# A change to a kernel

A Trainium2 kernel in Tile. Each change is traced through the code before it is run; then its result is given, and at the end why.

## The inputs

From the reference program:

~~~python
D_MODEL = 1024
BATCH = 1
SEQ = 256
DEPTH = 1
HEAD_DIM = 64
MIX_WIDTH = D_MODEL
NSA_HEADS = MIX_WIDTH // 2 // HEAD_DIM
NSA_KV_HEADS = 2
SWA_HEADS = MIX_WIDTH // 2 // HEAD_DIM
SWA_KV_HEADS = 2
CMP_BLOCK = 32
CMP_STRIDE = 16
CMP_HIDDEN = 256
SEL_BLOCK = 64
SEL_TOPK = 16
SEL_Q_CHUNK = 64
NSA_WINDOW = 512
SWA_WINDOW = 128
BAND_BLOCK = 128
N_NSA_BRANCHES = 3
D_FF = 2816
NORM_EPS = 1e-6
NEG_INF = -1e30
FORCE_SCORE = 1e9
ATTN_SCALE = HEAD_DIM ** -0.5
PROJ_SPLITS = (NSA_HEADS * HEAD_DIM, 2 * N_NSA_BRANCHES * NSA_KV_HEADS * HEAD_DIM, N_NSA_BRANCHES * NSA_HEADS, SWA_HEADS * HEAD_DIM, 2 * SWA_KV_HEADS * HEAD_DIM)
PROJ_WIDTH = sum(PROJ_SPLITS)
DEPTH_2 = 2
CHUNK = 64
MEM_LEN = 256
QBLOCK = 128
EPS = 1e-6
DIFF_HEADS = 4
DIFF_DK = 64
DIFF_DV = 2 * DIFF_DK
DIFF_SCALE = DIFF_DK ** -0.5
MLA_HEADS = 4
MLA_NOPE = 128
MLA_ROPE = 64
MLA_DV = 128
MLA_Q_LORA = 256
MLA_KV_LORA = 128
MLA_SCALE = (MLA_NOPE + MLA_ROPE) ** -0.5
ROPE_BASE = 10000.0
SB_DH = 64
def setup_inputs(seed=0):
    out = dict(first_inputs(seed))
    for name, value in second_inputs(seed + 1).items():
        if name != "x":
            out[name + "_2"] = value
    return out
def setup_inputs(seed=0):
    import zlib
    import numpy as np
    out = dict(_drawn_inputs(seed))
    spreads = {}
    factors = {'cmp_k_pos': 3.981,
     'cmp_k_b1': 8.0,
     'cmp_v_b1': 6.001,
     'swa_sinks': 2.835,
     'ev_norm_2': 3.238,
     'diff_lq1_2': 8.0,
     'diff_subln_2': 5.095,
     'mla_g_cq_2': 8.0,
     'mla_g_ckv_2': 8.0,
     'od_norm_2': 6.057,
     'xa_norm_2': 8.0,
     'xa_mem_norm_2': 8.0,
     'final_norm_2': 2.856}
    for name, (base, spread) in spreads.items():
        noise = np.random.default_rng([zlib.crc32(name.encode()), seed]).standard_normal(out[name].shape)
        drawn = base * np.exp(spread * noise) if base else spread * noise
        out[name] = jnp.asarray(drawn.astype(out[name].dtype))
    for name, factor in factors.items():
        out[name] = (out[name] * factor).astype(out[name].dtype)
    return out
~~~

## The kernel

This version passes the check below. Parts that the changes do not touch are left out, as marked.

~~~python
import math
from contextlib import ExitStack
import numpy as np
import concourse.bass as bass
import concourse.tile as tile
from concourse import mybir
F32 = mybir.dt.float32
F32R = mybir.dt.float32r
AF = mybir.ActivationFunctionType
OP = mybir.AluOpType
AX = mybir.AxisListType
P = 128
D = 1024
T = 256
KD = D // P
NEG = -1e30
LAMBDA_INIT = 0.8 - 0.6 * math.exp(-0.3 * 0)
def _consts():
    p = np.arange(P)[:, None]
# ... lines 20 to 28 stand in the diff
            q = tt * P + p
            s = np.arange((tt + 1) * P)[None, :]
            out.append(np.where(ok(q, s), val(q, s), NEG))
        return np.concatenate(out, 1)
    cols["dcausal"] = table(lambda q, s: -(q - s) * 1.0, lambda q, s: s <= q)
    cols["dband"] = table(lambda q, s: -(q - s) * 1.0, lambda q, s: (s <= q) & (q - s < 128))[:, P:]
    cols["ddiff"] = table(lambda q, s: -np.abs(q - s) * 1.0, lambda q, s: s // 64 <= q // 64)
    cols["dmla"] = table(lambda q, s: 0.0 * (q + s), lambda q, s: s // 64 <= q // 64)
    e = 16 * np.arange(15)[None, :] + 31
    cmp_ = [np.where(tt * P + p - e >= 0, -(tt * P + p - e) * 1.0, NEG) for tt in range(2)]
    cols["dcmp"] = np.concatenate(cmp_, 1)
    cols["cmpok"] = (p >= 31) * 1.0
    diag = np.where(p < k, 0.0, NEG)
    cols["sbmask"] = np.concatenate([diag, np.zeros((P, P)), diag], 1)
    half = 32
    inv = np.float32(10000.0) ** (-np.arange(half, dtype=np.float32) / np.float32(half))
    cs, sn = [], []
    for tt in range(2):
# ... lines 47 to 53 left out
    off, parts, at = {}, [], 0
# ... lines 55 to 59 left out
_CONST, _OFF = _consts()
ALL = slice(None)
# ... lines 62 to 72 left out
class Slabs:
    def __init__(self, nc, pools, plan):
        self.nc, self.pools, self.plan = nc, pools, plan
        self.used = self.loaded = self.queued = self.oldest = 0
        self.raw, self.parts, self.pieces = {}, {}, []
        self.record = []
    def load(self, upto):
        while self.loaded < min(upto, len(self.plan)):
            srcs, na, nb, _ = self.plan[self.loaded]
            t = self.pools[0].tile([P, 2048], F32, tag="raw", name=f"raw{self.loaded}")
            v = t[:, :na * nb].rearrange("p (a b) -> p a b", a=na)
            for at, src in srcs:
                self.nc.sync.dma_start(v[at], src)
            self.raw[self.loaded] = v
            self.loaded += 1
    def queue(self, upto):
        while self.queued < min(upto, len(self.plan)):
            i = self.queued
            _, na, nb, perm = self.plan[i]
            n = na * nb
            def start(i=i, na=na, n=n):
                hi = self.pools[1].tile([P, 2048], F32R, tag="hi", name=f"hi{i}")
                lo = self.pools[2].tile([P, 2048], F32R, tag="lo", name=f"lo{i}")
                self.parts[i] = tuple(t[:, :n].rearrange("p (a b) -> p a b", a=na) for t in (hi, lo))
            def piece(i, pick_o, pick_i):
                hv, lv = self.parts[i]
                rv = self.raw[i]
                self.nc.scalar.copy(pick_o(hv), pick_i(rv))
                self.nc.vector.tensor_sub(pick_o(lv), pick_i(rv), pick_o(hv).bitcast(F32))
            if perm is None:
                step = max(1, 1024 // nb)
                picks = [((lambda v, s=s: v[:, s:min(na, s + step)]),) * 2 for s in range(0, na, step)]
            else:
                picks = perm
            for j, (po, pi) in enumerate(picks):
                def run(i=i, j=j, po=po, pi=pi, start=start):
                    if j == 0:
                        start()
                    piece(i, po, pi)
                self.pieces.append((i, run))
            self.queued += 1
    def tick(self, n=1):
# ... lines 115 to 120 stand in the diff
        self.oldest = max(self.oldest, i + 1)
    def get(self, srcs, na, nb, perm=None, hold=0):
        if self.plan is None:
            self.record.append((srcs, na, nb, perm))
            return _Null(), _Null()
        i = self.used
        self.load(i + 3)
        self.queue(i + 1)
        while self.pieces and self.pieces[0][0] <= i:
            self.pieces.pop(0)[1]()
        self.oldest = i - hold
        self.raw.pop(i)
        self.load(i + 4)
        self.queue(i + 3)
        self.used += 1
        return self.parts.pop(i)
def body(tc: tile.TileContext, a: dict, out: bass.AP):
    plan = Slabs(None, None, None)
    program(_Null(), a, _Null(), plan, _Null())
    with ExitStack() as ctx:
        pools = [ctx.enter_context(tc.tile_pool(name=n, bufs=3)) for n in ("wraw", "whi", "wlo")]
# ... lines 142 to 145 left out
def flat(v):
    return v.rearrange("p a b -> p (a b)")
def two(v):
    return v.rearrange("p (c t) -> p c t", c=2)
def program(tc, a, out, W, nc):
    ctx = ExitStack()
    cp = ctx.enter_context(tc.tile_pool(name="cp", bufs=1))
    xp = ctx.enter_context(tc.tile_pool(name="xp", bufs=1))
    rp = ctx.enter_context(tc.tile_pool(name="rp", bufs=1))
# ... lines 155 to 157 left out
    pac = ctx.enter_context(tc.tile_pool(name="pac", bufs=1, space=bass.MemoryType.PSUM))
    mm = nc.tensor.matmul
# ... lines 160 to 163 left out
    def mm_bank():
        return pmm.tile([P, 512], F32, tag="mm", name=nm("mm"))
    def acc_bank(i):
        return pac.tile([P, 512], F32, tag=f"acc{i}", name=nm("acc"))
    def small(n, tag="sm"):
        return sp.tile([P, n], F32, tag=f"{tag}{n}", name=nm("sm"))
# ... lines 170 to 177 left out
    h = xp.tile([P, KD, T], F32, tag="h", name="h")
    hpair = h.rearrange("p (b j) t -> p j b t", j=4)
    ct = cp.tile([P, _CONST.shape[1]], F32, name="ct")
    def C(name):
        o, n = _OFF[name]
        return ct[:, o:o + n]
# ... lines 184 to 196 stand in the diff
        nc.gpsimd.dma_start(small_in[name], src)
    def fm(o, wh, wl, xt, k, first, last):
        xh, xl = xt
        mm(o, wh, xh[:, k, :], start=first, stop=False)
        mm(o, wh, xl[:, k, :], start=False, stop=False)
        mm(o, wl, xh[:, k, :], start=False, stop=last)
    def tm(o, wh, wl, xt, k, tt, first, last):
        xh, xl = xt
        s = slice(tt * P, (tt + 1) * P)
        mm(o, xh[:, k, s], wh, start=first, stop=False)
        mm(o, xh[:, k, s], wl, start=False, stop=False)
        mm(o, xl[:, k, s], wh, start=False, stop=last)
    KO = (0, 4, 1, 5, 2, 6, 3, 7)
    def cols_slab(w, c0, n, k0=0, k1=KD, perm=None, hold=0):
        return W.get([(ALL, wview(w)[:, k0:k1, c0:c0 + n])], k1 - k0, n, perm, hold)
    def rows_slab(w, i, n=D, hold=0):
        return W.get([(ALL, wview(w)[:, 2 * i:2 * i + 2, :])], 2, n, None, hold)
    def fm_unit(o, sl, c, xt, ks=range(KD)):
        for j, k in enumerate(ks):
            hv, lv = sl[0] if len(sl) == 1 else sl[k // 4]
# ... lines 217 to 225 left out
    def fm_pair_first(b, sl, xt):
        open_bank(b)
        hv, lv = sl
        k_outer([lambda k, f, l, c=c: fm(b[:, c * T:(c + 1) * T], hv[:, k, c * P:(c + 1) * P],
                                         lv[:, k, c * P:(c + 1) * P], xt, k, False, l and c == 1) for c in range(2)])
    def split_to(hi, lo, src, scale=None):
# ... lines 232 to 243 left out
    def rsqrt_col(src, n, m, y=None):
        v, hv, t = small(m, "v"), small(m, "hv"), small(m, "t")
        y = small(m, "y") if y is None else y
        nc.vector.tensor_scalar(v, src, 1.0 / n, 1e-6, op0=OP.mult, op1=OP.add)
        nc.vector.tensor_scalar(hv, v, 0.5, None, op0=OP.mult)
        yi = y.bitcast(mybir.dt.int32)
        nc.vector.tensor_scalar(yi, v.bitcast(mybir.dt.int32), 1, None, op0=OP.arith_shift_right)
        nc.vector.tensor_scalar(yi, yi, -1.0, float(0x5F3759DF - 0x80000000), op0=OP.mult, op1=OP.add)
        for _ in range(3):
            nc.vector.tensor_mul(t, y, y)
            nc.vector.tensor_mul(t, t, hv)
            nc.vector.scalar_tensor_tensor(y, t, 1.5, y, op0=OP.subtract, op1=OP.mult)
        return y
    def square_sums(views):
        s = rp.tile([P, 2, T], F32, tag="sq", name=nm("sqa"))
        for i, v in enumerate(views):
            if i == 0:
                nc.scalar.activation(s, v, AF.Square)
            else:
                q = rp.tile([P, 2, T], F32, tag="sp", name=nm("sqq"))
                nc.scalar.activation(q, v, AF.Square)
                nc.vector.tensor_add(flat(s), flat(s), flat(q))
        r = rp.tile([P, T], F32, tag="sra", name=nm("srm"))
        nc.vector.tensor_add(r, s[:, 0, :], s[:, 1, :])
        return r
    def col_sums(s, b, c0=0):
        for tt in range(2):
            mm(b[:, c0 + tt:c0 + tt + 1], s[:, tt * P:(tt + 1) * P], C("ones")[:, 0:1], start=True, stop=True)
    def diag(r):
        dg = rp.tile([P, T], F32, tag="dg", name=nm("dg"))
        for tt in range(2):
            nc.vector.tensor_scalar(dg[:, tt * P:(tt + 1) * P], ident, r[:, tt:tt + 1], None, op0=OP.mult)
        return dg
    def row_form(dg, b, tag="rb"):
        mm(b[:, :T], C("ones"), dg, start=True, stop=True)
        rb = rp.tile([P, T], F32, tag=tag, name=nm(tag))
        nc.scalar.copy(rb, b[:, :T])
        return rb
    def col(tag="rc"):
        return rp.tile([P, 2], F32, tag=tag, name=nm(tag), bufs=2)
    class X:
        def __init__(self, xt, first, second, n1=3, n2=5):
            self.xt, self.first, self.second, self.n1, self.n2 = xt, first, second, n1, n2
            self.n, self.rc, self.rb, self.wait = 0, None, None, []
        def done(self, f=None):
            self.n += 1
            if f is not None:
                self.wait.append(f)
# ... lines 292 to 301 left out
    class NextX:
        def __init__(self, gi, scale=1.0):
            self.gi, self.scale, self.xt, self.sq = gi, scale, None, None
        def gain(self, k):
            return gcol(self.gi, k)
        def squares(self, j):
            if self.sq is None:
                self.sq = xp.tile([P, KD, T], F32, tag="ol", name=nm("sq"))
            nc.scalar.activation(self.sq[:, 2 * j:2 * j + 2, :], hpair[:, j], AF.Square)
# ... lines 311 to 332 stand in the diff
            nc.vector.tensor_add(s[:, 0:4, :], s[:, 0:4, :], s[:, 4:8, :])
            nc.vector.tensor_add(s[:, 0:2, :], s[:, 0:2, :], s[:, 2:4, :])
            r = rp.tile([P, T], F32, tag=tag, name=nm(tag))
            nc.vector.tensor_add(r, s[:, 0, :], s[:, 1, :])
            return r
        def finish(self):
            W.tick(2)
            s = self.total(self.sq, "sra")
            b = acc_bank(0)
            def first():
                col_sums(s, b)
                r = rsqrt_col(b[:, 0:2], D, 2, col())
                x.dg = diag(r)
                return r
            x = X(self.xt, first, lambda: row_form(x.dg, b))
            return x
    class NextBlockX(NextX):
        def gain(self, k):
            return gg[:, k:k + 1]
        def squares(self, j):
            super().squares(j)
            if j == 0:
                self.sb = xp.tile([P, KD, T], F32, tag="oh", name="sb")
            for i in range(2):
                k = j + 4 * i
                nc.scalar.activation(self.sb[:, k, :], h[:, k, :], AF.Square, scale=gcol(G_FIN, k))
        def finish(self):
            W.tick(2)
            s1, s2 = self.total(self.sq, "sra"), self.total(self.sb, "srb")
# ... lines 362 to 375 left out
            def second():
                r = row_form(x.dg, b)
                rb1 = row_form(diag(r1s[0]), acc_bank(1), "rb1")
# ... lines 379 to 385 left out
    def ffn(fp, x, w_in, w_out, n_ff, swiglu, nxt, side=(), token_major=False):
        xt = x.xt
        ng = n_ff // 256
        accs, ready = [], []
        side = list(side)
        def out_chunks(q, i, slab):
            hv, lv = slab
            ah, al = ready[i]
            last = i == ng - 1
            for c in (q, q + 4):
                o = accs[q][:, (c // 4) * T:(c // 4 + 1) * T]
                cs = slice(c * P, (c + 1) * P)
# ... lines 398 to 418 left out
        def out_tokens(i):
            if not accs:
                accs.extend(acc_bank(j) for j in range(4))
            act = ready[i]
            hv, lv = rows_slab(w_out, i)
            for tt in range(2):
                for hf in range(2):
                    for j in range(2):
                        cs = slice(hf * 512, (hf + 1) * 512)
                        tm(accs[tt * 2 + hf], hv[:, j, cs], lv[:, j, cs], act, j, tt, i == 0 and j == 0,
                           i == ng - 1 and j == 1)
# ... lines 430 to 435 stand in the diff
            nc.vector.tensor_mul(s, s, over2(x.rb))
        def act(s, b):
            v = fp.tile([P, 2, T], F32, tag="fv", name=nm("fv"))
            if swiglu:
                nc.vector.tensor_mul(flat(v), b, flat(s))
            else:
                nc.vector.tensor_mul(s, two(b), over2(x.rb))
                nc.vector.scalar_tensor_tensor(v, s, 0.0, s, op0=OP.max, op1=OP.mult)
            ah = fp.tile([P, 2, T], F32R, tag="ah", name=nm("ah"), bufs=4)
            al = fp.tile([P, 2, T], F32R, tag="al", name=nm("al"), bufs=4)
            split_to(flat(ah), flat(al), flat(v))
# ... lines 447 to 449 left out
        for i in range(ng):
            s = fp.tile([P, 2, T], F32, tag="fs", name=nm("fs"))
            for part in range(2 if swiglu else 1):
                sl = cols_slab(w_in, part * n_ff + i * 256, 256)
                b = mm_bank()
                f = gate_act if swiglu and part == 0 else act
                if i == part == 0:
                    fm_pair_first(b, sl, xt)
                    x.done()
                    x.done(lambda s=s, b=b, f=f: f(s, b))
                    continue
                for c in range(2):
                    fm_unit(b[:, c * T:(c + 1) * T], [sl], c, xt)
                    x.done((lambda s=s, b=b, f=f: f(s, b)) if c else None)
            if i >= 1 and side:
# ... lines 465 to 473 stand in the diff
            self.slabs, self.index, self.banks, self.at = [], [], [], [0] * 8
        def slab(self, i):
            while len(self.slabs) <= i:
                n = len(self.slabs)
                if self.rows is None:
                    self.slabs.append(cols_slab(self.w, n * 256, 256, hold=n == 1))
                else:
                    self.slabs.append(W.get(self.rows(self.w, n * 256, 256), KD, 256, hold=n == 1))
                self.index.append(W.last())
            return self.slabs[i]
        def ahead(self, c, upto):
            if not self.banks:
                self.banks = [acc_bank(j) for j in range(4)]
            hv, lv = self.slab(c // 2)
            o = self.banks[c % 4][:, (c // 4) * T:(c // 4 + 1) * T]
            cs = slice((c % 2) * P, (c % 2 + 1) * P)
            for k in range(self.at[c], upto):
                fm(o, hv[:, k, cs], lv[:, k, cs], self.ot, k, k == 0, k == KD - 1)
            self.at[c] = upto
        def run(self, nxt):
            for c in range(KD):
                self.ahead(c, KD)
                if c % 2:
                    W.read(self.index[c // 2])
                if c < 7:
                    W.tick(2 if c == 1 else 1)
                if c >= 4:
                    nxt.bank(c - 4, self.banks[c - 4], late=True)
# ... lines 502 to 510 stand in the diff
                    nc.tensor.transpose(b[:, c * T + tt * P:c * T + (tt + 1) * P],
                                        src[:, tt, k * P:(k + 1) * P], ident)
            done(i, b)
    def mem_tokens():
        m = xp.tile([P, 2, D], F32, tag="oh", name="mtok")
# ... lines 516 to 537 stand in the diff
            split_to(xt[0][:, k, :], xt[1][:, k, :], mT[:, k, :], gcol((G_MEM0, G_MEM1)[l], k))
        memx[l] = (kvp.tile([P, KD, T], F32, tag="kT", name=nm("kT")),
                   kvp.tile([P, 2, D], F32, tag="vv", name=nm("vv")), xt)
    def mem_part(l, i):
        r, rb = memr
        kT, v, xt = memx[l]
        sl = cols_slab(a["xa_wkv_2"][l], i * 256, 256)
        b = mm_bank()
# ... lines 546 to 559 left out
    COLS = (slice(0, P), slice(P, 384))
    def softmax_neg(dst, ps, tab, scale, mneg, init=1e30):
        nc.vector.tensor_tensor_reduce(dst, ps, tab, scale, init, OP.add, OP.min, mneg)
    def expn(p, s, mneg, ssum):
        nc.scalar.activation(p, s, AF.Exp, bias=mneg, scale=-1.0, accum_out=ssum)
    def transposed(pool, blocks, bank, bufs=5):
# ... lines 566 to 588 left out
    def mixer(ap1, x, nxt):
        xt = x.xt
        w = a["w_mix_in"][0]
        cs_ = ExitStack()
        kall = ap1.tile([P, 528], F32, tag="kall", name="kall")
        qa = ap1.tile([P, 4, T], F32, tag="qa", name="qa")
        qb = ap1.tile([P, 4, T], F32, tag="qb", name="qb")
        vt = ap1.tile([P, 2, 408], F32, tag="vt", name="vt")
        gate = ap1.tile([P, 2, 24], F32, tag="gate", name="gate")
        vc = ap1.tile([15, 128], F32, tag="vc", name="vc")
        kvb = ap1.tile([P, 2, 256], F32, tag="kvb", name="kvb")
        kbT = ap1.tile([P, T], F32, tag="kbT", name="kbT")
        cq = cs_.enter_context(tc.tile_pool(name="cq", bufs=1))
        nc.gpsimd.memset(kall[:, 15:16], 0.0)
        flats = {}
        def q_slab(c0, i):
# ... lines 605 to 607 left out
            src = [((ALL, ALL, slice(g * P, (g + 1) * P)), wview(w)[:, :, c0 + g * T + i * P:c0 + g * T + (i + 1) * P])
                   for g in range(2)]
            return [W.get(src, KD, 256, qperm)]
        def halves(c0, n):
            return [cols_slab(w, c0, n, 4 * i, 4 * i + 4, hold=i) for i in range(2)]
        def flat_part(b, nme):
            rb = x.rb
# ... lines 615 to 621 left out
            fl = cq.tile([P, 16, 2, 15], F32, tag="flat", name=nm("flat"))
# ... lines 623 to 627 left out
            fh = cq.tile([P, 16, 30], F32R, tag=f"fh{nme}", name=f"fh{nme}")
            fo = cq.tile([P, 16, 30], F32R, tag=f"fl{nme}", name=f"fl{nme}")
# ... lines 630 to 634 left out
        sl = halves(512, 384)
        bs = [mm_bank() for _ in range(3)]
        def first(c):
            def f(k, start, stop):
                hv, lv = sl[k // 4]
                cs = slice(c * P, (c + 1) * P)
                fm(bs[c][:, :T], hv[:, k % 4, cs], lv[:, k % 4, cs], xt, k, start, stop)
            return f
        k_outer([first(c) for c in range(3)])
        x.done(lambda: flat_part(bs[0], "k"))
        x.done(lambda: flat_part(bs[1], "v"))
        x.done(lambda: nc.vector.tensor_mul(kall[:, 16:272], bs[2][:, :T], x.rb))
        def q_pair(q, c0, i):
            sl, b = q_slab(c0, i), mm_bank()
            for c in range(2):
                o = b[:, c * T:(c + 1) * T]
                fm_unit(o, sl, c, xt)
                x.done((lambda: [q_part(q, 2 * i + e, b[:, e * T:(e + 1) * T]) for e in range(2)]) if c else None)
# ... lines 653 to 703 stand in the diff
            nc.scalar.activation(u, u, AF.Exp, scale=-2.0 * math.sqrt(2.0 / math.pi))
# ... lines 705 to 743 stand in the diff
        st = {}
        def nsa_cols(tt):
            n = (tt + 1) * P
            return (slice(0, 15), slice(16, 16 + n), slice(272, 272 + n))
        def score(m):
            c, g = divmod(m % 8, 2)
            hd = g * 4 + c
            sl = -(2.0 ** -(hd + 1))
            gs = slice(g * 64, (g + 1) * 64)
            if m < 8:
                pps, sus = [], []
                for tt in range(2):
# ... lines 756 to 767 left out
                    cols = nsa_cols(tt)
# ... lines 769 to 789 left out
        def norm(m):
            if m < 8:
                pps, sus, hd = st[m]
                for tt in range(2):
                    pp, cf = pps[tt], small(3, "cf")
                    nc.vector.reciprocal(cf, sus[tt])
                    nc.vector.tensor_mul(cf, cf, gate[:, tt, hd * 3:hd * 3 + 3])
                    for j, cs in enumerate(nsa_cols(tt)):
                        nc.vector.tensor_scalar(pp[:, cs], pp[:, cs], cf[:, j:j + 1], None, op0=OP.mult)
            else:
                pp, su, es = st[m]
                cf = small(2, "cf")
                nc.vector.tensor_add(cf, su, es)
                nc.vector.reciprocal(cf, cf)
                for tt in range(2):
                    nc.vector.tensor_scalar(pp[:, COLS[tt]], pp[:, COLS[tt]], cf[:, tt:tt + 1], None, op0=OP.mult)
        tb_ = [0]
        def tr_bank():
            tb_[0] += 1
            return acc_bank(1 + tb_[0] % 3) if tb_[0] < 24 else mm_bank()
        def turn(m):
            if m < 8:
                (p0, p1), _, _ = st[m]
                r = []
                pc = pl.tile([15, T], F32, tag="pc", name=nm("pc"), bufs=2)
                for c0, tt in ((16, 0), (272, 1)):
                    b = tr_bank()
                    nc.tensor.transpose(b[:15, 384:512], (p0, p1)[tt][:, 0:15], ident)
                    r.append(transposed(pl, [p0[:, c0:c0 + P], p1[:, c0:c0 + P], p1[:, c0 + P:c0 + T]], b))
                    nc.scalar.copy(pc[:, tt * P:(tt + 1) * P], b[:15, 384:512])
# ... lines 820 to 823 left out
        def pv(m):
# ... lines 825 to 827 left out
            if m < 8:
                o = acc_bank(0)
                pts = [st.pop(m - 1), st.pop(m)]
                for step in range(5):
                    for g in range(2):
# ... lines 833 to 837 left out
                        elif step == 1:
                            mm(o[gs, P:T], vt[:, 1, v0:v0 + 64], ps[:, T:384], start=False, stop=False)
                        elif step == 2:
                            mm(o[gs, :T], vt[:, 0, 256 + v0:320 + v0], pw[:, 0:T], start=False, stop=False)
                        elif step == 3:
                            mm(o[gs, P:T], vt[:, 1, 256 + v0:320 + v0], pw[:, T:384], start=False, stop=False)
                        else:
                            mm(o[gs, :T], vc[:, v0:v0 + 64], pc, start=False, stop=True)
            else:
                o = mm_bank()
# ... lines 848 to 856 stand in the diff
        r = []
        for half in range(2):
            for g in range(2):
                r0 = half * 512 + g * 256
                r.append(((slice(g * 64, (g + 1) * 64), slice(half * 4, half * 4 + 4)),
                          w[r0:r0 + 256, c0:c0 + n].rearrange("(c d) n -> d c n", d=64)))
        return r
    @phase(ap1=1, pl=2)
    def even(ap1, pl, x, nxt):
        xt = x.xt
# ... lines 867 to 878 left out
        def halves(c0, n):
            return [cols_slab(w, c0, n, 4 * i, 4 * i + 4, hold=i) for i in range(2)]
        sl = halves(1536, 448)
# ... lines 882 to 886 left out
        css, ss = [], small(4, "ss")
        def latent_out():
            for tt in range(2):
                cs = pl.tile([P, 512], F32, tag="cs", name=nm("cs"))
                nc.scalar.activation(cs[:, :448], lat[tt][:, :448], AF.Copy, scale=x.rc[:, tt:tt + 1])
                j = pl.tile([P, 384], F32, tag="pT", name=nm("junk"), bufs=3)
                nc.scalar.activation(j[:, 0:256], cs[:, 0:256], AF.Square, scale=1.0 / 16.0,
                                     accum_out=ss[:, 2 * tt:2 * tt + 1])
                nc.scalar.activation(j[:, 256:384], cs[:, 256:384], AF.Square, scale=128.0 ** -0.5,
                                     accum_out=ss[:, 2 * tt + 1:2 * tt + 2])
                css.append(cs)
        def latent():
            r = rsqrt_col(ss, 1, 4)
            for tt in range(2):
                cs = css[tt]
# ... lines 902 to 940 left out
        rc = x.rc
# ... lines 942 to 967 left out
            mq = xp.tile([P, KD, T], F32, tag="xh", name="mq")
            mv = xp.tile([P, KD, T], F32, tag="xl", name="mv")
# ... lines 970 to 988 left out
                t1 = pl.tile([P, 512], F32, tag="cs", name=nm("r1"))[:, :256].rearrange("p (h e) -> p h e", h=4)
# ... lines 990 to 1116 left out
        plan = {0: lambda: v_unit(0), 1: lambda: v_unit(1), 2: q_up, 3: lambda: (q_rot(), kv_up()),
                7: sub_norm, 8: sub_T,
                9: lambda: [op.ahead(c, 4) for c in range(2)], 10: lambda: [op.ahead(c, 5) for c in range(4)]}
# ... lines 1120 to 1123 left out
        xt = x.xt
# ... lines 1125 to 1178 left out
        plan = {0: lambda: proj(3), 4: lambda: [op.ahead(c, 2) for c in range(4)],
                5: lambda: [op.ahead(c, 4) for c in range(4)], 6: lambda: [op.ahead(c, 6) for c in range(4)]}
# ... lines 1181 to 1183 left out
    def odd(ap8, pl, x, nxt):
        xt = x.xt
# ... lines 1186 to 1203 left out
        def v_part(i):
# ... lines 1205 to 1210 left out
            for tt in range(2):
                nc.scalar.activation(v[:, tt, i * T:(i + 1) * T], b[:, tt * T:(tt + 1) * T], AF.Copy,
                                     scale=x.rc[:, tt:tt + 1])
# ... lines 1214 to 1246 left out
        nc.scalar.preload_act_table_set("natural_log_exp_and_others")
        qk_part(1, 0)
        qk_part(1, 1)
        plan = {0: lambda: v_part(0), 1: lambda: (v_part(1), qk_part(2, 0), qk_part(2, 1)),
                2: lambda: v_part(2), 3: lambda: (qk_part(3, 0), qk_part(3, 1)), 4: lambda: v_part(3),
                7: lambda: [op.ahead(c, 6) for c in range(2)], 8: lambda: [op.ahead(c, 6) for c in range(2, 4)]}
        order = {}
# ... lines 1254 to 1270 stand in the diff
        load_small(f"w2{nme}", [P, 2, 64], a[f"cmp_{nme}_w2"][0].rearrange("(k p) n -> p k n", p=P))
    load_small("nsink", [P, 8], a["swa_sinks"][0].partition_broadcast(P))
    load_small("gq", [P, 256], a["mla_g_cq_2"][0].partition_broadcast(P))
    load_small("gkv", [P, 128], a["mla_g_ckv_2"][0].partition_broadcast(P))
    load_small("gsub", [P, 128], a["diff_subln_2"][0].partition_broadcast(P))
    small_in["lqk"] = cp.tile([P, 4, 64], F32, name="lqk")
# ... lines 1277 to 1292 stand in the diff
            posT[nme] = cp.tile([P, 16], F32, name=f"posT{nme}")
            nc.vector.tensor_copy(posT[nme], b[:, :16])
        nc.vector.tensor_scalar(small_in["nsink"], small_in["nsink"], -1.0, None, op0=OP.mult)
# ... lines 1296 to 1303 stand in the diff
    x = even(x, NextX(G_XA0))
    x = cross(x, 0, NextX(G_MLP0))
    x = ffn(x, a["mlp_w1_2"][0], a["mlp_w2_2"][0], 4096, False, NextX(G_OD), side(1))
    x = odd(x, NextX(G_XA1))
    x = cross(x, 1, NextX(G_MLP1))
    htok = xp.tile([P, 2, D], F32, tag="mT", name="htok")
    gb = xp.tile([P, D], F32, tag="oh", name="gfin")
    nc.gpsimd.dma_start(gb, a["final_norm_2"].partition_broadcast(P))
    def to_tok(tt):
        for hf in range(2):
            b = mm_bank()
            for j in range(4):
# ... lines 1316 to 1339 stand in the diff
_INS = [
    "x", "ffn1_norm", "ffn1_w_in", "ffn1_w_out", "mix_norm", "w_mix_in", "cmp_k_pos", "cmp_k_w1", "cmp_k_b1",
    "cmp_k_w2", "cmp_v_pos", "cmp_v_w1", "cmp_v_b1", "cmp_v_w2", "swa_sinks", "w_mix_out", "ffn2_norm",
    "ffn2_w_in", "ffn2_w_out", "final_norm", "mem_2", "ev_norm_2", "ev_w_in_2", "diff_lq1_2", "diff_lk1_2",
    "diff_lq2_2", "diff_lk2_2", "diff_subln_2", "mla_g_cq_2", "mla_w_uq_2", "mla_g_ckv_2", "mla_w_ukv_2",
# ... lines 1345 to 1361 left out
~~~

## The check

Each version is built for the chip and then run in the instruction-level simulator with its race detector on. The run must end, and the outputs must be finite and agree with the reference within bounds. A version can fail by a data race, a semaphore race, a deadlock, NaN or inf, wrong values, a read of memory that it has not written, or a refusal by the build. The simulator fills memory that was never written with NaN and refuses most reads of bytes that still belong to an earlier tile. Tile gives a tile its slot at its first write; tiles of one tag take their slots in the order in which the code first writes them, while other ready work may be reordered; a deadlock over slots is found when the kernel is built.

## Change 1, to the kernel above

~~~diff
--- before.py
+++ after.py
@@ -20,9 +20,9 @@
     k = np.arange(P)[None, :]
     cols = {}
     cols["ident"] = np.eye(P)
+    cols["ones"] = np.ones((P, P))
     cols["negu"] = np.where(p >= k, -1.0, 0.0)
     cols["neg1"] = -np.ones((P, P))
-    cols["ones"] = np.ones((P, P))
     def table(val, ok):
         out = []
         for tt in range(2):
@@ -115,6 +115,10 @@
         for _ in range(n):
             if self.pieces and self.pieces[0][0] <= self.oldest + 2:
                 self.pieces.pop(0)[1]()
+    def start(self):
+        if self.plan is not None:
+            self.load(3)
+            self.queue(2)
     def last(self):
         return self.used - 1
     def read(self, i):
@@ -184,13 +188,14 @@
     ident = C("ident")
     zeros = cp.tile([P, P], F32R, name="zeros")
     gT = cp.tile([P, 96], F32, name="gT")
+    g0T = cp.tile([P, KD], F32, name="g0T")
     gg = cp.tile([P, KD], F32, name="gg")
     gains = [a["ffn1_norm"][0], a["mix_norm"][0], a["ffn2_norm"][0], a["final_norm"], a["ev_norm_2"][0],
              a["od_norm_2"][0], a["xa_norm_2"][0], a["xa_norm_2"][1], a["xa_mem_norm_2"][0],
              a["xa_mem_norm_2"][1], a["mlp_norm_2"][0], a["mlp_norm_2"][1]]
     (G_FFN1, G_MIX, G_FFN2, G_FIN, G_EV, G_OD, G_XA0, G_XA1, G_MEM0, G_MEM1, G_MLP0, G_MLP1) = range(12)
     def gcol(gi, k):
-        return gT[:, gi * 8 + k:gi * 8 + k + 1]
+        return g0T[:, k:k + 1] if gi == 0 else gT[:, gi * 8 + k:gi * 8 + k + 1]
     small_in = {}
     def load_small(name, shape, src):
         small_in[name] = cp.tile(shape, F32, name=name)
@@ -311,22 +316,26 @@
         def bank(self, j, acc, late=False):
             if self.xt is None:
                 self.xt = pair("x")
-            hv = hpair[:, j]
-            if acc is not None:
-                av = two(acc)
+            hv, av = hpair[:, j], two(acc)
+            if self.scale is None:
+                src = av
+            else:
+                src = hv
                 if self.scale == 1.0:
                     nc.vector.tensor_add(hv, av, hv)
                 else:
                     nc.vector.scalar_tensor_tensor(hv, av, self.scale, hv, op0=OP.mult, op1=OP.add)
             xh, xl = self.xt
-            for k in (j, j + 4):
-                nc.scalar.activation(xh[:, k, :], h[:, k, :], AF.Copy, scale=self.gain(k))
-            for k in (j, j + 4):
-                nc.vector.scalar_tensor_tensor(xl[:, k, :], h[:, k, :], self.gain(k), xh[:, k, :].bitcast(F32),
+            for i in range(2):
+                k = j + 4 * i
+                nc.scalar.activation(xh[:, k, :], src[:, i, :], AF.Copy, scale=self.gain(k))
+            for i in range(2):
+                k = j + 4 * i
+                nc.vector.scalar_tensor_tensor(xl[:, k, :], src[:, i, :], self.gain(k), xh[:, k, :].bitcast(F32),
                                                op0=OP.mult, op1=OP.subtract)
             if not late:
                 self.squares(j)
-            elif j == 3:
+            elif j == 3 and self.scale is not None:
                 for i in range(4):
                     self.squares(i)
         def total(self, s, tag):
@@ -430,6 +439,17 @@
                     if i == ng - 1:
                         nxt(tt, hf, accs[tt * 2 + hf])
                 W.tick()
+        def out_tokens_last():
+            slabs = [rows_slab(w_out, ng - 2), rows_slab(w_out, ng - 1, hold=1)]
+            for tt in range(2):
+                for hf in range(2):
+                    cs = slice(hf * 512, (hf + 1) * 512)
+                    for e in range(2):
+                        hv, lv = slabs[e]
+                        for j in range(2):
+                            tm(accs[tt * 2 + hf], hv[:, j, cs], lv[:, j, cs], ready[ng - 2 + e], j, tt, False,
+                               e == j == 1)
+                    nxt(tt, hf, accs[tt * 2 + hf])
         def gate_act(s, b):
             nc.vector.tensor_mul(s, two(b), over2(x.rb))
             nc.scalar.activation(s, s, AF.Silu)
@@ -465,9 +485,11 @@
                 side.pop(0)()
             if i >= lag:
                 part_out(i - lag)
+        if token_major:
+            return out_tokens_last()
         for i in range(ng - lag, ng):
             part_out(i)
-        return None if token_major else nxt.finish()
+        return nxt.finish()
     class OutProj:
         def __init__(self, ot, w, rows=None):
             self.ot, self.w, self.rows = ot, w, rows
@@ -502,9 +524,9 @@
             return nxt.finish()
     mT = xp.tile([P, KD, T], F32, tag="mT", name="mT")
     memr, memx, posT = [], {}, {}
-    def tok_to_feat(src, done):
-        for i in range(4):
-            b = mm_bank()
+    def tok_to_feat(src, done, bank, which=range(4)):
+        for i in which:
+            b = bank(i)
             for c in range(2):
                 for tt in range(2):
                     k = i + 4 * c
@@ -516,22 +538,22 @@
         for tt in range(2):
             nc.gpsimd.dma_start(m[:, tt, :], a["mem_2"][0, tt * P:(tt + 1) * P, :])
         return m
-    def mem_load(m):
+    def mem_load(m, half):
         mp = mT.rearrange("p (b j) t -> p j b t", j=4)
-        tok_to_feat(m, lambda i, b: nc.scalar.copy(mp[:, i], two(b)))
-        s = square_sums([mp[:, j] for j in range(4)])
-        memr.append(s)
+        tok_to_feat(m, lambda i, b: nc.scalar.copy(mp[:, i], two(b)), lambda i: mm_bank(), (2 * half, 2 * half + 1))
+        if half:
+            memr.append(square_sums([mp[:, j] for j in range(4)]))
     def mem_stats():
         s = memr.pop()
         b = mm_bank()
         col_sums(s, b)
         r = cp.tile([P, 2], F32, name="memrc")
-        nc.vector.tensor_copy(r, rsqrt_col(b[:, 0:2], D, 2))
-        memr.append(r)
+        rsqrt_col(b[:, 0:2], D, 2, r)
+        memr.extend([r, diag(r)])
     def mem_prep(l):
         if l == 0:
             rb = cp.tile([P, T], F32, name="memrb")
-            nc.vector.tensor_copy(rb, row_form(diag(memr[0]), mm_bank(), "rb1"))
+            nc.vector.tensor_copy(rb, row_form(memr.pop(), mm_bank(), "rb1"))
             memr.append(rb)
         xt = pair("o")
         for k in range(KD):
@@ -653,51 +675,34 @@
         q_pair(qa, 0, 0)
         q_pair(qa, 0, 1)
         rc = x.rc
-        sl = halves(896, 408)
-        bk = acc_bank(0)
-        for tt in range(2):
-            b = mm_bank()
-            for k in range(KD):
-                tm(b[:, :408], sl[k // 4][0][:, k % 4, :], sl[k // 4][1][:, k % 4, :], xt, k, tt, k == 0, k == KD - 1)
-            nc.scalar.activation(vt[:, tt, :], b[:, :408], AF.Copy, scale=rc[:, tt:tt + 1])
-            W.tick()
-        hid = {}
-        for nme in ("k", "v"):
+        hid, hts, cacc = {}, {}, {}
+        def cmp_part(nme, s):
+            if s == 0:
+                cacc[nme] = acc_bank(1 if nme == "k" else 2)
             fh, fo = flats[nme]
             wv = a[f"cmp_{nme}_w1"][0].rearrange("(j p) n -> p j n", p=P)
-            b = mm_bank()
-            for s in range(2):
-                hv, lv = W.get([(ALL, wv[:, 8 * s:8 * s + 8, :])], 8, 256)
-                for j in range(8):
-                    jj = 8 * s + j
-                    o = b[:30, :256]
-                    mm(o, fh[:, jj, :], hv[:, j, :], start=jj == 0, stop=False)
-                    mm(o, fh[:, jj, :], lv[:, j, :], start=False, stop=False)
-                    mm(o, fo[:, jj, :], hv[:, j, :], start=False, stop=jj == 15)
-                W.tick()
-            h1 = cq.tile([30, 256], F32, tag=f"h1{nme}", name=f"h1{nme}")
-            nc.scalar.copy(h1, b[:30, :256])
-            hid[nme] = h1
-            if nme == "k":
-                for tt in range(2):
-                    nc.tensor.transpose(bk[:, tt * P:(tt + 1) * P], vt[:, tt, 128:256], ident)
-                nc.scalar.copy(kall[:, 272:528], bk[:, :T])
-                nc.scalar.activation(gate, vt[:, :, 384:408], AF.Exp, scale=-1.0)
-                nc.vector.tensor_scalar(gate, gate, 1.0, None, op0=OP.add)
-                nc.vector.reciprocal(gate, gate)
-                g0 = gate[:, 0, :].rearrange("p (h b) -> p h b", b=3)[:, :, 0]
-                nc.vector.tensor_scalar(g0, g0, C("cmpok"), None, op0=OP.mult)
+            hv, lv = W.get([(ALL, wv[:, 8 * s:8 * s + 8, :])], 8, 256)
+            o = cacc[nme][:30, :256]
+            for j in range(8):
+                jj = 8 * s + j
+                mm(o, fh[:, jj, :], hv[:, j, :], start=jj == 0, stop=False)
+                mm(o, fh[:, jj, :], lv[:, j, :], start=False, stop=False)
+                mm(o, fo[:, jj, :], hv[:, j, :], start=False, stop=jj == 15)
+            W.tick()
+            if s == 1:
+                hid[nme] = ap1.tile([30, 256], F32, tag="h1", name=f"h1{nme}")
+                nc.scalar.copy(hid[nme], o)
         def hidden_T(nme):
-            bt = acc_bank(1 if nme == "k" else 2)
+            bt = acc_bank(3)
             for k in range(2):
                 nc.tensor.transpose(bt[:, k * 30:(k + 1) * 30], hid[nme][:, k * P:(k + 1) * P], ident[:30, :30])
             nc.tensor.transpose(bt[:, 60:62], small_in[f"b1{nme}"], ident[:2, :2])
             b1T = small(2, "b1T")
             nc.vector.tensor_copy(b1T, bt[:, 60:62])
-            ht = cq.tile([P, 2, 30], F32, tag=f"ht{nme}", name=f"ht{nme}")
+            ht = ap1.tile([P, 2, 30], F32, tag="ht", name=f"ht{nme}")
             nc.vector.tensor_add(ht, bt[:, :60].rearrange("p (k c) -> p k c", k=2),
                                  b1T.unsqueeze(2).to_broadcast([P, 2, 30]))
-            u = cq.tile([P, 2, 30], F32, tag=f"u{nme}", name=f"u{nme}")
+            u = ap1.tile([P, 2, 30], F32, tag="u", name=f"u{nme}")
             nc.vector.tensor_mul(u, ht, ht)
             nc.vector.tensor_scalar(u, u, 0.044715, 1.0, op0=OP.mult, op1=OP.add)
             nc.vector.tensor_mul(u, u, ht)
@@ -705,39 +710,70 @@
             nc.vector.tensor_scalar(u, u, 1.0, None, op0=OP.add)
             nc.vector.reciprocal(u, u)
             nc.vector.tensor_mul(ht, ht, u)
-            return ht
-        ekv = cols_slab(w, 1816, 256)
-        bk = acc_bank(3)
-        hts = {}
-        for tt in range(2):
+            hts[nme] = ht
+        def kv_window():
+            sl = halves(896, 408)
+            for tt in range(2):
+                b = mm_bank()
+                for k in range(KD):
+                    tm(b[:, :408], sl[k // 4][0][:, k % 4, :], sl[k // 4][1][:, k % 4, :], xt, k, tt, k == 0,
+                       k == KD - 1)
+                nc.scalar.activation(vt[:, tt, :], b[:, :408], AF.Copy, scale=rc[:, tt:tt + 1])
+                W.tick()
+        def gates():
+            nc.scalar.activation(gate, vt[:, :, 384:408], AF.Exp, scale=-1.0)
+            nc.vector.tensor_scalar(gate, gate, 1.0, None, op0=OP.add)
+            nc.vector.reciprocal(gate, gate)
+            g0 = gate[:, 0, :].rearrange("p (h b) -> p h b", b=3)[:, :, 0]
+            nc.vector.tensor_scalar(g0, g0, C("cmpok"), None, op0=OP.mult)
+        def keys_T():
+            b = acc_bank(0)
+            for tt in range(2):
+                nc.tensor.transpose(b[:, tt * P:(tt + 1) * P], vt[:, tt, 128:256], ident)
+            nc.scalar.copy(kall[:, 272:528], b[:, :T])
+            b = acc_bank(3)
+            for g in range(2):
+                for k in range(2):
+                    mm(b[g * 64:(g + 1) * 64, :15], small_in["w2k"][:, k, :], hts["k"][:, k, g * 15:(g + 1) * 15],
+                       start=k == 0, stop=k == 1)
+            nc.vector.tensor_copy(kall[:, 0:15], b[:, :15])
+        def second_keys():
+            sl = cols_slab(w, 1816, 256)
             b = mm_bank()
-            for k in range(KD):
-                tm(b[:, :256], ekv[0][:, k, :], ekv[1][:, k, :], xt, k, tt, k == 0, k == KD - 1)
-            nc.scalar.activation(kvb[:, tt, :], b[:, :256], AF.Copy, scale=rc[:, tt:tt + 1])
-            W.tick()
-            nme = "kv"[tt]
-            hts[nme] = hidden_T(nme)
+            for tt in range(2):
+                for k in range(KD):
+                    tm(b[:, tt * T:(tt + 1) * T], sl[0][:, k, :], sl[1][:, k, :], xt, k, tt, k == 0, k == KD - 1)
+                W.tick()
+            for tt in range(2):
+                nc.scalar.activation(kvb[:, tt, :], b[:, tt * T:(tt + 1) * T], AF.Copy, scale=rc[:, tt:tt + 1])
+        def values_c():
+            b = acc_bank(2)
+            for g in range(2):
+                for k in range(2):
+                    mm(b[:15, g * 64:(g + 1) * 64], hts["v"][:, k, g * 15:(g + 1) * 15], small_in["w2v"][:, k, :],
+                       start=k == 0, stop=k == 1)
+            nc.vector.tensor_copy(vc, b[:15, :128])
+        def second_T():
+            b = acc_bank(3)
+            for tt in range(2):
+                nc.tensor.transpose(b[:, tt * P:(tt + 1) * P], kvb[:, tt, 0:128], ident)
+            nc.scalar.copy(kbT, b[:, :T])
+        cmp_part("k", 0)
         q_pair(qb, 1304, 0)
-        for tt in range(2):
-            nc.tensor.transpose(bk[:, tt * P:(tt + 1) * P], kvb[:, tt, 0:128], ident)
-        nc.scalar.copy(kbT, bk[:, :T])
-        b = acc_bank(0)
-        for g in range(2):
-            for k in range(2):
-                mm(b[g * 64:(g + 1) * 64, :15], small_in["w2k"][:, k, :], hts["k"][:, k, g * 15:(g + 1) * 15],
-                   start=k == 0, stop=k == 1)
-        nc.vector.tensor_copy(kall[:, 0:15], b[:, :15])
-        b = acc_bank(1)
-        for g in range(2):
-            for k in range(2):
-                mm(b[:15, g * 64:(g + 1) * 64], hts["v"][:, k, g * 15:(g + 1) * 15], small_in["w2v"][:, k, :],
-                   start=k == 0, stop=k == 1)
-        nc.vector.tensor_copy(vc, b[:15, :128])
+        cmp_part("k", 1)
+        q_pair(qb, 1304, 1)
+        hidden_T("k")
+        cmp_part("v", 0)
+        kv_window()
+        cmp_part("v", 1)
+        gates()
+        keys_T()
         cs_.close()
         with ExitStack() as ax:
             pl = ax.enter_context(tc.tile_pool(name="ap3m", bufs=2))
-            return attend(pl, nxt, qa, qb, lambda: q_pair(qb, 1304, 1), kall, vt, vc, gate, kvb, kbT)
-    def attend(pl, nxt, qa, qb, qb_rest, kall, vt, vc, gate, kvb, kbT):
+            return attend(pl, nxt, qa, qb, [lambda: (hidden_T("v"), second_keys()), lambda: (values_c(), second_T())],
+                          kall, vt, vc, gate, kvb, kbT)
+    def attend(pl, nxt, qa, qb, fills, kall, vt, vc, gate, kvb, kbT):
         ot = pair("o")
         dca, dcm, dbd = C("dcausal"), C("dcmp"), (C("dcausal")[:, :P], C("dband"))
         ns = small_in["nsink"]
@@ -848,9 +884,10 @@
                 pv_pair(o, lambda kt, g: kvb[:, kt, 128 + g * 64:192 + g * 64], [st.pop(m - 1), st.pop(m)])
             split_to(ot[0][:, ch, :], ot[1][:, ch, :], o[:, :T])
         op = OutProj(ot, a["w_mix_out"][0], mixer_rows)
-        plan = {0: qb_rest,
-                14: lambda: op.ahead(0, 4), 15: lambda: op.ahead(1, 4), 16: lambda: op.ahead(2, 4),
-                17: lambda: op.ahead(3, 4), 18: lambda: [op.ahead(c, 6) for c in range(4)]}
+        plan = {0: fills[0], 1: fills[1]}
+        for i, c, k in ((11, 0, 4), (12, 1, 4), (13, 2, 4), (14, 3, 4), (15, 0, 5), (15, 1, 5), (16, 2, 5), (16, 3, 5),
+                        (17, 0, 6), (17, 1, 6), (18, 2, 6), (18, 3, 6)):
+            plan[i] = lambda c=c, k=k, f=plan.get(i, lambda: None): (f(), op.ahead(c, k))
         pipeline(16, [(3, pv), (2, turn), (1, norm), (0, score)], lambda i: plan.get(i, lambda: None)())
         return op.run(nxt)
     def mixer_rows(w, c0, n):
@@ -1254,17 +1291,21 @@
         pipeline(8, [(1, soft), (0, score), (1, keep), (2, pv)], lambda i: plan.get(i, lambda: None)())
         return op.run(nxt)
     tok = xp.tile([P, 2, D], F32, tag="ol", name="xtok")
+    grow = cp.tile([96, P], F32, name="grow")
+    grow0 = rp.tile([P, T], F32, tag="dg", name="grow0")[:, :P]
     for hf in range(2):
         for tt in range(2):
             (nc.sync if tt == 0 else nc.scalar).dma_start(
                 tok[:, tt, hf * 512:(hf + 1) * 512], a["x"][0, tt * P:(tt + 1) * P, hf * 512:(hf + 1) * 512])
-    nc.scalar.dma_start(ct[:, :P], a["consts"][:, :P])
-    grow = rp.tile([96, P], F32, tag="dg", name="grow")
+        if hf == 0:
+            nc.scalar.dma_start(ct[:, :2 * P], a["consts"][:, :2 * P])
+            nc.scalar.dma_start(grow0[:8, :], gains[0].rearrange("(k p) -> k p", p=P))
+    W.start()
     for i, g in enumerate(gains):
         nc.gpsimd.dma_start(grow[i * 8:(i + 1) * 8, :], g.rearrange("(k p) -> k p", p=P))
-    nc.scalar.dma_start(ct[:, P:], a["consts"][:, P:])
     nc.vector.memset(zeros.bitcast(F32), 0.0)
     mtok = mem_tokens()
+    nc.gpsimd.dma_start(ct[:, 2 * P:], a["consts"][:, 2 * P:])
     for nme in ("k", "v"):
         load_small(f"pos{nme}", [16, P], a[f"cmp_{nme}_pos"][0].rearrange("(j q) d -> j (q d)", q=2))
         load_small(f"b1{nme}", [2, P], a[f"cmp_{nme}_b1"][0].rearrange("(k p) -> k p", p=P))
@@ -1277,16 +1318,26 @@
     for i, n in enumerate(("diff_lq1_2", "diff_lk1_2", "diff_lq2_2", "diff_lk2_2")):
         nc.gpsimd.dma_start(small_in["lqk"][:, i, :], a[n][0].partition_broadcast(P))
     b = mm_bank()
-    nc.tensor.transpose(b[:, :96], grow, ident[:96, :96])
-    nc.vector.tensor_copy(gT, b[:, :96])
-    nc.vector.tensor_mul(gg, gT[:, G_FIN * 8:G_FIN * 8 + 8], gT[:, G_EV * 8:G_EV * 8 + 8])
-    nxt = NextX(G_FFN1)
+    nc.tensor.transpose(b[:, :8], grow0[:8, :], ident[:8, :8])
+    nc.vector.tensor_copy(g0T, b[:, :8])
+    nxt = NextX(G_FFN1, None)
+    starts = []
     def first_bank(i, b):
+        nxt.bank(i, b, late=True)
+        starts.append(b)
+    tok_to_feat(tok, first_bank, acc_bank)
+    W.tick(2)
+    for i, b in enumerate(starts):
         nc.scalar.copy(hpair[:, i], two(b))
-        nxt.bank(i, None)
-    tok_to_feat(tok, first_bank)
+    W.tick(1)
+    for i in range(4):
+        nxt.squares(i)
     x = nxt.finish()
     def small_prep():
+        b = mm_bank()
+        nc.tensor.transpose(b[:, :96], grow, ident[:96, :96])
+        nc.vector.tensor_copy(gT, b[:, :96])
+        nc.vector.tensor_mul(gg, gT[:, G_FIN * 8:G_FIN * 8 + 8], gT[:, G_EV * 8:G_EV * 8 + 8])
         for nme in ("k", "v"):
             b = mm_bank()
             nc.tensor.transpose(b[:, :16], small_in[f"pos{nme}"], ident[:16, :16])
@@ -1296,8 +1347,10 @@
     def side(l):
         parts = [lambda i=i: mem_part(l, i) for i in range(8)]
         if l == 0:
-            return [lambda: mem_load(mtok), lambda: (mem_stats(), small_prep(), mem_prep(0))] + parts
-        return [lambda: mem_prep(1)] + parts
+            return [lambda: mem_load(mtok, 0), lambda: mem_load(mtok, 1), lambda: (mem_stats(), small_prep()),
+                    lambda: mem_prep(0), parts[0], parts[1], lambda: (parts[2](), parts[3]()), parts[4],
+                    lambda: (parts[5](), parts[6]()), parts[7]]
+        return [lambda: mem_prep(1), lambda: None] + parts
     x = ffn(x, a["ffn1_w_in"][0], a["ffn1_w_out"][0], 2816, True, NextX(G_MIX, 0.5), side(0))
     x = mixer(x, NextX(G_FFN2))
     x = ffn(x, a["ffn2_w_in"][0], a["ffn2_w_out"][0], 2816, True, NextBlockX(None, 0.5))
@@ -1316,24 +1369,32 @@
                 nc.tensor.transpose(b[:, j * P:(j + 1) * P], h[:, hf * 4 + j, tt * P:(tt + 1) * P], ident)
             nc.scalar.copy(htok[:, tt, hf * 512:(hf + 1) * 512], b)
     fss = {}
+    eps = cp.tile([P, 1], F32, name="eps")
+    nc.vector.memset(eps, 1e-6)
+    nc.scalar.preload_act_table_set("sqrt_and_others")
     def last_bank(tt, hf, acc):
         if hf == 0:
             fss[tt] = small(2, "fss")
         ss = fss[tt]
-        s = slice(hf * 512, (hf + 1) * 512)
+        s0, s = slice(0, 512), slice(hf * 512, (hf + 1) * 512)
         nc.vector.tensor_add(htok[:, tt, s], acc, htok[:, tt, s])
         j = rp.tile([P, 2, T], F32, tag="sp", name=nm("junk"))
-        j = flat(j)
-        nc.scalar.activation(j, htok[:, tt, s], AF.Square, accum_out=ss[:, hf:hf + 1])
+        nc.scalar.activation(flat(j), htok[:, tt, s], AF.Square, accum_out=ss[:, hf:hf + 1])
         if hf == 0:
+            nc.vector.tensor_mul(htok[:, tt, s0], htok[:, tt, s0], gb[:, s0])
             return
-        s1 = small(1, "fs1")
-        nc.vector.tensor_add(s1, ss[:, 0:1], ss[:, 1:2])
-        r = rsqrt_col(s1, D, 1)
-        for q in range(2):
-            s = slice(q * 512, (q + 1) * 512)
-            nc.vector.scalar_tensor_tensor(htok[:, tt, s], htok[:, tt, s], r, gb[:, s], op0=OP.mult, op1=OP.mult)
-            (nc.sync, nc.scalar)[q].dma_start(out[0, tt * P:(tt + 1) * P, s], htok[:, tt, s])
+        v, y, t = small(1, "fv"), small(1, "fy"), small(1, "ft")
+        nc.vector.tensor_scalar(v, ss[:, 0:1], ss[:, 1:2], 1.0 / D, op0=OP.add, op1=OP.mult)
+        nc.scalar.activation(y, v, AF.Sqrt, bias=eps)
+        nc.vector.tensor_scalar(v, v, 1e-6, -0.5, op0=OP.add, op1=OP.mult)
+        nc.vector.reciprocal(y, y)
+        nc.vector.tensor_mul(t, y, y)
+        nc.vector.tensor_scalar(t, t, v, 1.5, op0=OP.mult, op1=OP.add)
+        nc.vector.tensor_mul(y, y, t)
+        nc.scalar.activation(htok[:, tt, s0], htok[:, tt, s0], AF.Copy, scale=y)
+        nc.scalar.dma_start(out[0, tt * P:(tt + 1) * P, s0], htok[:, tt, s0])
+        nc.vector.scalar_tensor_tensor(htok[:, tt, s], htok[:, tt, s], y, gb[:, s], op0=OP.mult, op1=OP.mult)
+        nc.sync.dma_start(out[0, tt * P:(tt + 1) * P, s], htok[:, tt, s])
     ffn(x, a["mlp_w1_2"][1], a["mlp_w2_2"][1], 4096, False, last_bank,
         [lambda: to_tok(0), lambda: to_tok(1)], token_major=True)
     ctx.close()
~~~

### Trace

1. Hunks in order.
 - `_consts`: "ones" moves to the second column block.
 - `Slabs.start`: loads three raw slabs, queues two.
 - `g0T`, and `gcol` for gain 0.
 - `NextX.bank`: with scale None the source is PSUM.
 - `out_tokens_last`: last two row slabs, accs[0..3].
 - `tok_to_feat` takes a bank function; memory work splits into halves; `mem_stats` keeps `diag(r)` in tag "dg".
 - Mixer reorder: `cmp_part` on acc1/acc2, `hidden_T` on acc3, tags h1/ht/u in `ap1`, two fills.
 - `attend` plan: `op.ahead` from step 11 instead of 14.
 - Start-up: `grow`, `grow0`, split `ct` load.
 - Sides regrouped; final norm by Sqrt plus one Newton step.

2. Constants. The first 2P columns now hold ident and ones, and `ct[:, :2 * P]` loads both before `col_sums` and `row_form` need them. The rest arrives by gpsimd DMA into disjoint columns. Offsets come from `_OFF`. Closed.

3. `W.start`. Is a raw, hi or lo slot exceeded? Raw: three loads into three slots. Two slabs are queued; a 1024x256 slab (na=8, nb=256) gives step 4, so two pieces each. Start-up ticks 2+1+2 run at most four pieces, and the fifth finds `self.pieces` empty. The first `get` (i=0) finds `parts[0]` built, pops raw 0, and then loads slab 3. Slots 0, 1, 2 of hi/lo suffice.

4. First activation. `src = av` is PSUM. The ScalarE copy reads PSUM with a pointer scale from SBUF `g0T`; the VectorE op has one PSUM input (`src`) and one SBUF input (`xh`), so it respects the limit of one PSUM tensor input that the Trainium skill states on its PSUM page. `g0T` is written from `grow0` before `tok_to_feat`. `h` is written by `nc.scalar.copy(hpair[:, i], two(b))` before `squares`. `sq` takes tag "ol" after `tok` has been read. `finish` re-takes acc0 after its last reader, the copy. Closed.

5. Gains. Who reads `gT` before `small_prep`? Only G_FFN1 is used earlier, and it goes to `g0T`. `mem_prep(0)` follows as the fourth side item, and `G_MIX` is read at the end of ffn1. `grow` has its own cp tile.

6. Memory state. `memr`: [s], then pop, then [r, dg], then `memr.pop()` and append give [r, rb], as `r, rb = memr` expects. "dg" from `mem_stats` at i=3 comes after x.dg was consumed at done 5 (i=1), and is read at i=4. Side lists have 10 items; ffn1 has ng=11, so i=1..10 pops all of them. Closed.

7. `out_tokens_last`. Slabs ng-2 and ng-1 are both live, `hold=1`, three slots. The last stop is at `e == j == 1`. It fits lag 2; the line that sets lag is left out.

8. Mixer order. h1k is read by `hidden_T("k")` before h1v is written; htk is read in `keys_T` before `hidden_T("v")` writes htv. `cs_.close()` follows the last flats reader, `cmp_part("v", 1)`. acc1 holds k sums over s=0,1 and acc2 v sums; between them only acc3 and mm banks are taken. `vc` is written at step 1, while `pv` starts at step 3. kvb and kbT are ready by step 1, ahead of m=8. In `second_keys`, the tt=1 start clears only bits after the tt=0 group is finished, so its data stays. `kv_window` ticks with oldest=i-1, so at most slab i+1 is built: three slots. Closed.

9. The `attend` plan. Old: `ahead(0)` at 14, `ahead(1)` at 15, `ahead(2)` at 16, `ahead(3)` at 17. New: 11, 12, 13, 14. Is the input ready? pv(7) runs at step 10 (lag 3), so chunks 0..3 exist at 11; chunk 4 (pv(9), step 12) is used at 15; chunk 5 (pv(11), step 14) at 17. Data is in order.

10. Are the banks free? `self.banks = [acc_bank(j) for j in range(4)]` names tags acc0..3; each takes its single slot (`bufs=1`) at first write: acc0 at 11, acc1 at 12, acc2 at 13, acc3 at 14. They remain held until `nxt.bank(c - 4, self.banks[c - 4], late=True)` in `run`, after the pipeline.

11. The competitor: `return acc_bank(1 + tb_[0] % 3) if tb_[0] < 24 else mm_bank()`, which the diff does not touch. `turn(m)` runs at step m+2. For m=0..7 the printed loop `for c0, tt in ((16, 0), (272, 1))` makes two calls, so 16 calls by step 9. The branch for m>=8 is left out. Its data is one 384-column set (`COLS`), three blocks, which fits one bank in one `transposed` call; one call per m is the natural count.

12. Does that count agree with the passing version? Calls 17..24 fall at steps 10..17: 18 acc1 (step 11), 19 acc2 (12), 20 acc3 (13), 21 acc1 (14), 22 acc2 (15), 23 acc3 (16), 24 mm (17). The old plan first wrote acc1 at 15, acc2 at 16, acc3 at 17: each exactly one step after the last turn on that tag, and limit 24 excludes the call that would collide. The agreement is exact on all three tags.

13. With the new plan acc1 is taken by `op` at step 12, acc2 at 13, acc3 at 14. Call 21 at step 14 still asks for acc1, call 22 for acc2 and call 23 for acc3. Tiles of one tag take the slot in code order, so the transpose for m=12 waits for op.banks[1]. That bank is freed only after `run` has accumulated ot chunks 6 and 7, which need pv(13) and pv(15), which need turn(12) and later. This is a cycle. If the hidden branch made two calls per m, calls 21..23 would fall at steps 12, 12, 13, and the outcome would depend on the order inside a step.

14. Final norm, briefly. (ss0+ss1)/D, Sqrt with an eps pointer bias, v = -(m+eps)/2, y(1.5 + v·y²): correct Newton. The first half is pre-multiplied by gb, the second in the fused op. Correct.

15. Weighing. Every other place closes. The early `op.ahead` calls take acc1..acc3 while `tr_bank` still hands them out through call 23. That would be found when slots are assigned, before any value is computed. The remaining doubt is the unprinted branch of `turn`. The forecast is a slot deadlock.

Verdict before the run: it deadlocks (chance of passing: 14 in 100).

### Result

The version deadlocked.

~~~text
DeadlockException: Deadlock detected!
Tile acc336_4245 (needed by I-4246, InstMatmult from kernel.py::589) is waiting for a slot of tag 'acc1' of pool 'pac' (bufs=1); all of that tag's slots are held by acc315_4131.
Tile raw60_4458 (needed by I-4459, InstDMACopy from kernel.py::85) is waiting for a slot of tag 'raw' of pool 'wraw' (bufs=3); all of that tag's slots are held by raw57_4134, raw58_4224, raw59_4390.
If the tiles on a line above must be live at the same time, raise bufs= for their tag or give some of them another tag.
  line 1419, in kernel: with tile.TileContext(nc) as tc:
~~~

## Trying a fix

Step 13 found this: `acc315_4131` on `acc1` fits `op.banks[1]`, and `acc336_4245`, wanted by I-4246, fits call 21 of `tr_bank`, likely at step 14. `raw60_4458` waits behind it. The limit 24 must move three steps earlier with the plan, to 21.

~~~diff
--- before.py
+++ after.py
@@ -843,5 +843,5 @@
         def tr_bank():
             tb_[0] += 1
-            return acc_bank(1 + tb_[0] % 3) if tb_[0] < 24 else mm_bank()
+            return acc_bank(1 + tb_[0] % 3) if tb_[0] < 21 else mm_bank()
         def turn(m):
             if m < 8:
~~~

With limit 21 the last calls on `acc1`, `acc2` and `acc3` are 18, 19 and 20, at steps 11, 12 and 13, each one step before `op.ahead` writes that bank. Calls 21 to 23 join call 24 on mm banks, which a copy should free without waiting for the output projection. The count of one call per later m rests on an unprinted branch. A second fault hidden in the large change, in the start-up or the final norm, is the main risk. Chance of passing: 84 in 100.

The patched version passed the check.

The run confirms that limit 21 cures the deadlock for the check; the patched version was not run on a chip. "must move" to 21 is too strong: by the same count a lower limit would also keep `tr_bank` off the banks. Calls 21 to 23 give up their `pac` banks and share the mm banks; the early `op.ahead` calls stay. One call per later head remains a guess at a left-out branch, which the pass fits but does not prove.

## Why change 1 failed

With `bufs=1` a tag has one slot, held until the last use of its tile, and tiles of one tag are first written in code order. A transpose that feeds the projection therefore cannot wait for a bank that the projection frees only at its end. The rule comes from the slot order given under "The check" and from the message. Before the change, acc1, acc2 and acc3 were first written by the projection at steps 15, 16 and 17, each one step after the last `tr_bank` call on that tag, by the same count.

On a chip. The build stops while the instructions are being ordered, so no program exists and nothing reaches a chip.

The trace in hindsight. The forecast was right. Steps 10 to 13 decided it: banks first written at 11 to 14 against `tr_bank` calls 21 to 23 at steps 14 to 16.

Step 11 rested on a left-out branch, "one call per m is the natural count", supported in step 12 by the old limit of 24. Step 7 left the lag line open; the patched version keeps `out_tokens_last`, so its pass settles that doubt for this check. It also shows that no second fault which the check can find was hidden in the mixer, the start-up or the final norm.

To carry over. When a change makes a long-held PSUM accumulator start earlier, list every other user of its `bufs=1` tag by pipeline step and recompute any call-count limit that kept them apart. Here the limit `tb_[0] < 24` matched the old starting steps exactly and was left unchanged.
